# A change to a kernel

A Trainium2 kernel in raw Bass. Each change is traced through the code before it is run; then its result is given, and at the end why.

## The inputs

From the reference program:

~~~python
D_MODEL = 1024
BATCH = 1
SEQ = 1024
DEPTH = 2
DEC_BATCH = 8
DEC_SEQ = 16
PAST_LEN = 256
CHUNK = 64
N_EVEN = (DEPTH + 1) // 2
N_ODD = DEPTH // 2
EPS = 1e-6
F32 = jnp.float32
FOX_HEADS = 8
FOX_HEAD_DIM = 64
FOX_WIDTH = FOX_HEADS * FOX_HEAD_DIM
FOX_QBLOCK = 128
FOX_F_BIAS = 4.0
ML_HEADS = 4
ML_HEAD_DIM = 128
ML_WIDTH = ML_HEADS * ML_HEAD_DIM
ML_CONV = 4
ML_F_BIAS = 3.0
GLA_HEADS = 4
GLA_DK = 128
GLA_DV = 256
GLA_KW = GLA_HEADS * GLA_DK
GLA_VW = GLA_HEADS * GLA_DV
GLA_RANK = 16
GLA_TAU = 16.0
D_FF = 4 * D_MODEL
EVEN_SPLITS = (FOX_WIDTH, FOX_WIDTH, FOX_WIDTH, FOX_HEADS,
               2 * ML_WIDTH, ML_WIDTH, ML_WIDTH, ML_HEADS, ML_HEADS)
EVEN_IN = 3 * FOX_WIDTH + FOX_HEADS + 4 * ML_WIDTH + 2 * ML_HEADS
ODD_SPLITS = (GLA_KW, GLA_KW, GLA_VW, GLA_VW, GLA_RANK)
ODD_IN = 2 * GLA_KW + 2 * GLA_VW + GLA_RANK
kernel_name = "fox_mlstm_gla_streaming_step"
_drawn_inputs = setup_inputs
def setup_inputs(seed: int = 0) -> dict:
    key = jax.random.key(seed)
    ks = iter(jax.random.split(key, 32))
    def nrm(shape, scale=1.0):
        return jax.random.normal(next(ks), shape, F32) * scale
    D = D_MODEL
    return {
        "x_prompt": nrm((BATCH, SEQ, D)),
        "x_sample": nrm((DEC_BATCH, DEC_SEQ, D)),
        "cache_fox_k": nrm((N_EVEN, DEC_BATCH, PAST_LEN, FOX_HEADS, FOX_HEAD_DIM)),
        "cache_fox_v": nrm((N_EVEN, DEC_BATCH, PAST_LEN, FOX_HEADS, FOX_HEAD_DIM)),
        "cache_fox_logf": jax.nn.log_sigmoid(FOX_F_BIAS + nrm((N_EVEN, DEC_BATCH, PAST_LEN, FOX_HEADS))),
        "state_mlstm_c": nrm((N_EVEN, DEC_BATCH, ML_HEADS, ML_HEAD_DIM, ML_HEAD_DIM), 0.5),
        "state_mlstm_n": nrm((N_EVEN, DEC_BATCH, ML_HEADS, ML_HEAD_DIM), 0.5),
        "state_mlstm_m": nrm((N_EVEN, DEC_BATCH, ML_HEADS)),
        "state_mlstm_conv": nrm((N_EVEN, DEC_BATCH, ML_CONV - 1, 2 * ML_WIDTH)),
        "state_gla_s": nrm((N_ODD, DEC_BATCH, GLA_HEADS, GLA_DK, GLA_DV)),
        "norm_mix": 1.0 + nrm((DEPTH, D), 0.05),
        "norm_ffn": 1.0 + nrm((DEPTH, D), 0.05),
        "norm_final": 1.0 + nrm((D,), 0.05),
        "w_in_even": nrm((N_EVEN, D, EVEN_IN), D ** -0.5),
        "b_fox_f": FOX_F_BIAS + nrm((N_EVEN, FOX_HEADS), 0.5),
        "conv_w_ml": nrm((N_EVEN, ML_CONV, 2 * ML_WIDTH), ML_CONV ** -0.5),
        "conv_b_ml": nrm((N_EVEN, 2 * ML_WIDTH), 0.02),
        "b_ml_i": nrm((N_EVEN, ML_HEADS), 0.1),
        "b_ml_f": ML_F_BIAS + nrm((N_EVEN, ML_HEADS), 0.5),
        "g_ml": 1.0 + nrm((N_EVEN, ML_WIDTH), 0.05),
        "w_in_odd": nrm((N_ODD, D, ODD_IN), D ** -0.5),
        "w_gla_a2": nrm((N_ODD, GLA_RANK, GLA_KW), GLA_RANK ** -0.5),
        "b_gla_a": nrm((N_ODD, GLA_KW), 0.02),
        "g_gla": 1.0 + nrm((N_ODD, GLA_VW), 0.05),
        "w_out": nrm((DEPTH, D, D), D ** -0.5),
        "w_ff1": nrm((DEPTH, D, D_FF), D ** -0.5),
        "w_ff2": nrm((DEPTH, D_FF, D), D_FF ** -0.5),
    }
def setup_inputs(seed=0):
    import zlib
    import numpy as np
    out = dict(_drawn_inputs(seed))
    spreads = {}
    factors = {'cache_fox_logf': 2.783, 'b_gla_a': 5.824, 'g_gla': 3.23}
    for name, (base, spread) in spreads.items():
        noise = np.random.default_rng([zlib.crc32(name.encode()), seed]).standard_normal(out[name].shape)
        drawn = base * np.exp(spread * noise) if base else spread * noise
        out[name] = __import__('jax').numpy.asarray(drawn.astype(out[name].dtype))
    for name, factor in factors.items():
        out[name] = (out[name] * factor).astype(out[name].dtype)
    return out
~~~

## The kernel

This version passes the check below. Parts that the changes do not touch are left out, as marked.

~~~python
from contextlib import ExitStack
import numpy as np
import concourse.bass as bass
from concourse import mybir
F32 = mybir.dt.float32
F32R = mybir.dt.float32r
ALU = mybir.AluOpType
ACT = mybir.ActivationFunctionType
AX = mybir.AxisListType
P = 128
D = 1024
KC = D // P
SEQ, NSEQ, STEP, PAST = 1024, 8, 16, 256
T = SEQ + NSEQ * STEP
NT = T // P
PT = SEQ // P
GN = T // 3
FH, FD = 8, 64
MH, MD = 4, 128
GH, GK, GV = 4, 128, 256
TAPS = 4
FF = 4 * D
SLAB = 2048
COLS = 256
EPS = 1e-6
BIG = 1e30
TAU = 16.0
LEVELS = [64, 32, 16, 8, 4, 2, 1]
UNIT = 4672
UPAD = 3 + SEQ + NSEQ * (STEP + 3)
E_FQ, E_FK, E_FV, E_FF, E_MQK, E_MV, E_MO, E_MI, E_MF = 0, 512, 1024, 1536, 1544, 2568, 3080, 3592, 3596
O_GQ, O_GK, O_GV, O_GG, O_GA = 0, 512, 1024, 2048, 3072
C_ID, C_MQ, C_MC, C_MB, C_ONE, C_MW, C_IND, C_C16 = 0, 128, 256, 384, 512, 640, 880, 888
# ... lines 34 to 48 left out
    sel = np.zeros((P, 8, P), np.float32)
# ... lines 50 to 64 left out
def link(eng, sem, count, instruction):
    count[0] += 1
    instruction.then_inc(sem, 1)
    eng.wait_ge(sem, count[0])
def streaming_step(nc, i, o, scratch, park_mo, park_mv, park_gv, park_cb):
    ctx = ExitStack()
    with ctx:
        def sb(name, shape):
            return ctx.enter_context(nc.sbuf_tensor(name, shape, F32))
        def sem(name):
            return ctx.enter_context(nc.semaphore(name))
# ... lines 76 to 79 left out
        def span(start, end, of=pairs):
            q = start // (2 * UNIT)
            assert end <= (q + 1) * 2 * UNIT
            return of[q][:, start - q * 2 * UNIT:end - q * 2 * UNIT]
        raw = sb("raw", [P, 2, SLAB])
        at_split = -(-nc.sbuf_base // 32) * 32
        lend = sb("lend", [P, 4 * SLAB])
        split = nc.alloc_sbuf_tensor_at("split", [P, 2, 2, SLAB], F32R, offset=at_split)
        masks = sb("masks", [P, C_N])
        sel = sb("sel", [P, 8, P])
        spare = sb("spare", [P, 2048])
        glrow = sb("glrow", [P, T])
        small = sb("small", [P, 920])
# ... lines 93 to 98 stand in the diff
            used[0] += n
            assert used[0] <= 920
# ... lines 101 to 107 left out
        def mask(c, n=P):
            return masks[:, c:c + n]
        ident = mask(C_ID)
# ... lines 111 to 113 left out
        gbias = few(3)
        lfT = few(NT * 8).rearrange("p (n h) -> p n h", n=NT)
# ... lines 116 to 120 left out
        pe_stage, act_stage, dve_stage, pool_stage = (sem(n) for n in ("pe_stage", "act_stage", "dve_stage", "pool_stage"))
        dve_own, act_own, pool_own = sem("dve_own"), sem("act_own"), sem("pool_own")
        raw_in = [sem("raw_in0"), sem("raw_in1")]
        hi_ready, lo_ready, slab_begun = sem("hi_ready"), sem("lo_ready"), sem("slab_begun")
        const_in, sel_in, param_in, gate_in, later_in, level_in, ga_in = (
            sem(n) for n in ("const_in", "sel_in", "param_in", "gate_in", "later_in", "level_in", "ga_in"))
        gain_in = sem("gain_in")
        out_done = sem("out_done")
        parked = sem("parked")
        par_tr, par_ev = sem("par_tr"), sem("par_ev")
        sq_done, tr_ready, tr_taken, root_ready = (sem(n) for n in ("sq_done", "tr_ready", "tr_taken", "root_ready"))
        xs_ready, x_in = sem("xs_ready"), [sem(f"x_in{r}") for r in range(3)]
# ... lines 133 to 141 stand in the diff
        s_kt, s_kts, s_q, s_s, s_mx, s_p, s_pn, s_pt, s_pts, s_o, s_oev = (
            sem("s_" + n) for n in ("kt", "kts", "q", "s", "mx", "p", "pn", "pt", "pts", "o", "oev"))
        fn_in = [sem("fn_in0"), sem("fn_in1")]
# ... lines 145 to 153 left out
        piece_out = [sem(f"piece_out{r}") for r in range(3)]
        back_in = sem("back_in")
# ... lines 156 to 165 left out
        def columns(w, at):
            return w[:, at:at + COLS].rearrange("(k p) n -> p k n", p=P)
        def slabs_of(w, at, n):
# ... lines 169 to 177 stand in the diff
        HB = 512
        BLOCKS = FF // HB
        ODD = MLP0 + 4 * BLOCKS
# ... lines 181 to 183 left out
        GV0 = ODD + len(odd_slabs)
# ... lines 185 to 190 left out
        def hi_of(act, n, blk=0, free=False):
            act.wait_ge(raw_in[n % 2], raw_count(n) + blk * 32)
            if not free:
                act.wait_ge(slab_begun, blk * 4 + n)
            act.activation(split[:, n % 2, 0, :], raw[:, n % 2, :], ACT.Copy).then_inc(hi_ready, 1)
        def lo_of(pool, n, blk=0):
            pool.wait_ge(hi_ready, blk * 4 + (n + 1))
            pool.tensor_tensor(split[:, n % 2, 1, :], raw[:, n % 2, :], split[:, n % 2, 0, :], ALU.subtract).then_inc(lo_ready, 1)
# ... lines 199 to 204 left out
        def enter(eng, stage):
            for s in (pe_stage, act_stage, dve_stage, pool_stage):
                eng.wait_ge(s, stage)
# ... lines 208 to 215 stand in the diff
            return wide(k).rearrange("p (n d) -> p n d", n=NT)
# ... lines 217 to 223 left out
        MQ, MK, FK, FQ = fm(4), fm(5), fm(6), fm(7)
        FV, MO = tm(0, 512), fm(6)
# ... lines 226 to 345 left out
        def proj_fm(pe, bank, slab, c0, h):
            for k in range(KC):
                for q, (a, b) in enumerate(PASSES):
                    for n in range(3):
                        last = pe.matmul(ps[:, bank + n, 0:GN], weights(slab, a, k, c0, P),
                                         h[b][:, k, n * GN:(n + 1) * GN],
                                         start=(k == 0 and q == 0), stop=(k == KC - 1 and q == 2))
                        begin(last, c0 == 0 and k == 0 and q == 0 and n == 0)
            return last
        def proj_tm(pe, out, slab, h, n, first):
            for k in range(KC):
                for q, (a, b) in enumerate(PASSES):
                    last = pe.matmul(out, h[b][:, k, n * P:(n + 1) * P], weights(slab, a, k, 0, COLS),
                                     start=(k == 0 and q == 0), stop=(k == KC - 1 and q == 2))
                    begin(last, first and k == 0 and q == 0)
            return last
# ... lines 362 to 364 left out
        def as_groups(row):
            return row.rearrange("p (g t) -> p g t", g=3)
# ... lines 367 to 438 left out
                def pieces(j, bank, chunks):
                    half, n = j // NT, j % NT
                    for k in chunks:
                        for q, (a, b) in enumerate(PASSES):
                            one = pe.matmul(ps[:, bank, :], hid[b][:, k, n * P:(n + 1) * P],
                                            weights(base + 2 + half, a, k, 0, 512, 512),
                                            start=(k == 0 and q == 0), stop=(k == HC - 1 and q == 2))
                            begin(one, n == 0 and q == 0 and k == (0, HC - 1)[half])
                    return one
# ... lines 448 to 505 left out
        def mlp_dve(dve, layer, x, hid):
# ... lines 507 to 526 left out
            def final_tiles(add):
                for n in range(NT + 1):
# ... lines 529 to 538 left out
                    dve.scalar_tensor_tensor(out=unit(0, D, (m % 4) * D), in0=x[:, m], scalar=rstd[:, m:m + 1],
# ... lines 540 to 552 stand in the diff
        ecl = few(2 * 32).rearrange("p (r h b) -> p r h b", r=2, h=GH)
# ... lines 554 to 560 stand in the diff
        ident_r, mask_r = junk256_r[:, 0:P], junk256_r[:, P:2 * P]
        def head_rows(h):
            r = 64 * (h % 2)
# ... lines 564 to 570 stand in the diff
        def take(n):
            place[0] += n
            return span(place[0] - n, place[0])
        KIN = [take(1024) for _ in range(2)] + [lend[:, 3 * T + 1024 * r:3 * T + 1024 * (r + 1)] for r in range(2)]
# ... lines 575 to 614 left out
        RING = []
# ... lines 616 to 637 left out
        def sample(row):
            return row[:, SEQ:T].rearrange("p (b t) -> p b t", b=NSEQ)
        def starts(n):
            return slice(SEQ, T, STEP) if n else slice(0, SEQ, P)
        GATE_ST = (glrow[:, :], spare[:, 0:T])
        PIECE_ST = [spare[:, T + COLS * r:T + COLS * (r + 1)] for r in range(3)]
# ... lines 644 to 650 left out
        def _(sp):
            def place_of(n, chunk):
                return raw[:, n % 2, :].rearrange("p (k n) -> p k n", n=chunk)
            def load(n, src):
# ... lines 655 to 661 left out
                else:
                    sp.dma_start(place_of(n, COLS), src).then_inc(raw_in[n % 2], 16)
            def tokens_in(x):
                for g in range(3):
                    last = min(3 * g + 3, PT)
                    sp.dma_start(x[:, 3 * g:last], i["x_prompt"][0, 3 * g * P:last * P, :].rearrange("(n p) d -> p n d", p=P)
                                 ).then_inc(x_in[g], 16)
                    if g == 0:
                        sp.wait_ge(param_in, 16 * 6)
# ... lines 671 to 685 stand in the diff
                    tokens_in(tokens(2))
            def mlp(layer, base):
                w1 = i["w_ff1"][layer].rearrange("(k p) (b n) -> b p k n", p=P, n=COLS)
                w2 = i["w_ff2"][layer].rearrange("(b k p) n -> b p k n", p=P, k=HC)
                with sp.Fori(0, BLOCKS) as blk:
                    for j, w in ((0, w1), (1, w1), (2, w2), (3, w2)):
                        n = base + j
                        sp.wait_ge(lo_ready, blk * 4 + (n - 1))
                        src = w[bass.ds(blk * 2 + j, 1)] if j < 2 else w[bass.ds(blk, 1), :, :, (j - 2) * 512:(j - 1) * 512]
                        src = src.rearrange("o p k n -> (o p) k n")
                        sp.dma_start(place_of(n, COLS if j < 2 else 512), src).then_inc(raw_in[n % 2], 16)
            mlp(0, MLP0)
            for n, src in enumerate(odd_slabs):
                load(ODD + n, src)
                if ODD + n == OUT1 + 1:
# ... lines 701 to 708 left out
                    for g in range(3):
                        at = slice(3 * g * D, (3 * g + 3) * D)
                        sp.dma_start(wide(6)[:, at], scratch[:, at]).then_inc(x_in[g], 16)
            mlp(1, MLP1)
        @block.gpsimd
        def _(pool):
            outs, pown = [0], [0]
            def put(dst, src):
                outs[0] += 16
                pool.dma_start(dst, src).then_inc(out_done, 16)
            def gain(k):
# ... lines 720 to 726 stand in the diff
                pool.dma_start(mbefore[0:4, 1:9], i["state_mlstm_m"][0].rearrange("b h -> h b")).then_inc(gate_in, 16)
            pool.memset(mbefore[0:4, 0:1], 0.0)
# ... lines 729 to 739 left out
            def pieces_out(first):
                for j in range(first, first + NT):
                    pool.wait_ge(tmj_taken, j + 1)
                    pool.dma_start(piece_to(j), PIECE_ST[j % 3]).then_inc(piece_out[j % 3], 16)
# ... lines 744 to 806 stand in the diff
            pool.memset(QB[0], 0.0)
# ... lines 808 to 812 left out
            for b in range(NSEQ):
                if b >= 4:
# ... lines 815 to 820 stand in the diff
                               park_mv[n * P:(n + 1) * P].rearrange("p (h d) -> p h d", h=MH)).then_inc(back_in, 16)
            leave(pool, pool_stage)
            enter(pool, S_ML)
            pool.dma_start(fm(6), park_mo).then_inc(back_in, 16)
# ... lines 825 to 946 left out
        def _(pe):
# ... lines 948 to 959 left out
            def fm_jobs(jobs, base, before):
                for j in range(jobs):
                    if j % 2 == 0:
                        pe.wait_ge(lo_ready, base + j // 2 + 1)
# ... lines 964 to 1004 stand in the diff
                    w = min(512, width - c)
# ... lines 1006 to 1013 left out
            def probs(j):
# ... lines 1015 to 1018 left out
                for t in range(q + 1):
                    last = pe.transpose(ps[:, 4 + t // 4, (t % 4) * P:(t % 4 + 1) * P], PR[j % 2][:, t * P:(t + 1) * P], ident)
# ... lines 1021 to 1026 stand in the diff
                for t in range(q + 1):
                    last = pe.matmul(ps[:, 6 + j % 2, 0:FD], PTS[j % 2][:, t * P:(t + 1) * P], FV[:, t, h * FD:(h + 1) * FD],
# ... lines 1029 to 1069 left out
            def seq_scores(b):
# ... lines 1071 to 1079 left out
                pe.matmul(out[:, 256:384], ident, mask(C_MW + 112 - STEP * b), start=False, stop=True).then_inc(s_s, 1)
# ... lines 1081 to 1083 left out
            for b in range(NSEQ):
                if b + 1 < NSEQ:
                    seq_scores(b + 1)
                if b + 2 < NSEQ:
                    seq_keys(b + 2)
# ... lines 1089 to 1102 stand in the diff
            for n in range(PT):
                if n >= 1:
# ... lines 1105 to 1182 left out
            def gate_job(j, m):
                pe.wait_ge(fm_taken, 20 + j - 1)
# ... lines 1185 to 1191 left out
            pe.wait_ge(ga_in, 16)
# ... lines 1193 to 1199 stand in the diff
            leave(pe, pe_stage)
            enter(pe, S_GLA)
            pe.wait_ge(level_in, 16)
            def ring_ready(e):
                if e >= 4:
                    what, n, _ = RING[e - 4]
# ... lines 1206 to 1296 left out
        def _(act):
# ... lines 1298 to 1322 left out
            for j in range(20):
# ... lines 1324 to 1327 left out
                if j < KC:
# ... lines 1329 to 1336 left out
                    act.activation(conv_out(j)[:, 0:SEQ], u[:, 0:SEQ], ACT.Identity, scale=conv_w[:, 0, j:j + 1],
                                   bias=conv_b[:, j:j + 1])
                    act.activation(sample(conv_out(j)), conv_seq(j)[:, :, 0:STEP], ACT.Identity,
                                   scale=conv_w[:, 0, j:j + 1], bias=conv_b[:, j:j + 1]).then_inc(fm_taken, 1)
                elif j < 12:
                    act.activation(as_groups(FQ[:, j - 8]), group(j), ACT.Copy, scale=FD ** -0.5).then_inc(fm_taken, 1)
                elif j < 16:
                    act.activation(as_groups(FK[:, j - 12]), group(j), ACT.Copy).then_inc(fm_taken, 1)
                else:
                    if j >= 18:
                        act.wait_ge(row_out[j % 2], 16)
# ... lines 1348 to 1366 stand in the diff
                    act.wait_ge(f_s, PT * (h - 1))
                act.activation(KP[h % 2][0][r], FK[r, h // 2, 0:SEQ], ACT.Copy)
                act.activation(QP[h % 2][0][r], FQ[r, h // 2, 0:SEQ], ACT.Copy).then_inc(f_kh, 1)
            def high_sums(h):
# ... lines 1371 to 1396 stand in the diff
                    high_parts(h + 1)
                    high_sums(h + 1)
# ... lines 1399 to 1402 left out
                src = ps[:, 2 * (j % 2):2 * (j % 2) + 2, :].rearrange("p b k -> p (b k)")[:, 0:w]
# ... lines 1404 to 1581 left out
        def _(dve):
            own = [0]
            def after(ins):
                link(dve, dve_own, own, ins)
# ... lines 1586 to 1590 left out
            def conv(j):
                dve.wait_ge(fm_taken, j + 1)
                u, v = conv_in(j), conv_out(j)
                for tap in range(1, TAPS):
                    w = conv_w[:, tap, j:j + 1]
                    first = dve.scalar_tensor_tensor(out=v[:, 0:SEQ], in0=u[:, tap:tap + SEQ], scalar=w, in1=v[:, 0:SEQ],
# ... lines 1597 to 1602 left out
                dve.tensor_copy(convstate[:, j, 3:27].rearrange("p (b t) -> p b t", b=NSEQ),
                                conv_seq(j)[:, :, STEP:STEP + 3]).then_inc(conv_done, 1)
            for j in range(KC):
                conv(j)
            def pieces(first):
                for j in range(first, first + 4 * NT):
                    dve.wait_ge(tmj_ready, j + 1)
# ... lines 1610 to 1651 stand in the diff
                h, q = fox_jobs[j] if j < NJ else (0, 0)
                if j < NJ:
                    dve.wait_ge(f_s, j + 1)
                    top, negative = list(row_of(j))[:2]
                    src = ps[:, 2 * (j % 2):2 * (j % 2) + 2, :].rearrange("p b k -> p (b k)")[:, 0:(q + 1) * P]
                    own[0] += 1
                    dve.tensor_reduce(top, src, AX.X, ALU.max).then_inc(dve_own, 1)
# ... lines 1659 to 1674 left out
            def output(j, inverted):
                h, q = fox_jobs[j]
                dve.wait_ge(f_o, j + 1)
# ... lines 1678 to 1686 stand in the diff
                if j >= 1:
# ... lines 1688 to 1769 left out
            for h in range(MH):
# ... lines 1771 to 1780 left out
                for b in range(NSEQ):
                    e = b * STEP + STEP - 1
                    last = dve.scalar_tensor_tensor(out=CNS[:, b], in0=CNS[:, b], scalar=GB[:, h, e:e + 1],
                                                    in1=ps[:, 5 + b // 3, (b % 3) * 129:(b % 3 + 1) * 129],
                                                    op0=ALU.mult, op1=ALU.add)
                after(last)
# ... lines 1787 to 1793 stand in the diff
            after(dve.tensor_tensor(RD, RD, enmT.rearrange("p n h -> p (n h)"), ALU.max))
            after(dve.reciprocal(HSC, RD))
            after(dve.tensor_tensor(SSQ, SSQ, HSC, ALU.mult))
            after(dve.tensor_tensor(SSQ, SSQ, HSC, ALU.mult))
            dve.tensor_scalar(SSQ, SSQ, 1.0 / MD, EPS, ALU.mult, ALU.add).then_inc(h_mean, 1)
# ... lines 1799 to 1941 left out
~~~

## The check

Each version is built for the chip and then run in the instruction-level simulator with its race detector on. The run must end, and the outputs must be finite and agree with the reference within bounds. A version can fail by a data race, a semaphore race, a deadlock, NaN or inf, wrong values, a read of memory that it has not written, or a refusal by the build. The simulator fills memory that was never written with NaN and refuses most reads of bytes that still belong to an earlier tile.

## Change 1, to the kernel above

~~~diff
--- before.py
+++ after.py
@@ -93,6 +93,7 @@
         at_junk = -(-nc.sbuf_base // 32) * 32
         junk256 = sb("junk256", [P, GV])[:, :]
         junk256_r = nc.alloc_sbuf_tensor_at("junk256_r", [P, GV], F32R, offset=at_junk)
+        FKST = sb("key_rows", [P, 512])[:, :]
         ps = ctx.enter_context(nc.psum_tensor("ps", [P, 8, 512], F32))
         used = [0]
         def few(n):
@@ -133,9 +134,10 @@
         fm_ready, fm_taken, tmj_ready, tmj_taken, gate_ready = (
             sem(n) for n in ("fm_ready", "fm_taken", "tmj_ready", "tmj_taken", "gate_ready"))
         conv_ready, conv_done = sem("conv_ready"), sem("conv_done")
-        g_a, g_b, g_rows, g_tr, g_cols = (sem(n) for n in ("g_a", "g_b", "g_rows", "g_tr", "g_cols"))
+        g_raw, g_a, g_b, g_rows, g_tr, g_cols = (sem(n) for n in ("g_raw", "g_a", "g_b", "g_rows", "g_tr", "g_cols"))
         fkT_ready, fkT_taken = sem("fkT_ready"), sem("fkT_taken")
-        fk_out = [sem("fk_out0"), sem("fk_out1")]
+        fk_out = sem("fk_out")
+        fv_in = [sem("fv_in0"), sem("fv_in1")]
         row_out = [sem("row_out0"), sem("row_out1")]
         f_qz, f_kh, f_nh, f_s, f_mx, f_p, f_pt, f_pts, f_o, f_oev, f_ot = (
             sem(n) for n in ("f_qz", "f_kh", "f_nh", "f_s", "f_mx", "f_p", "f_pt", "f_pts", "f_o", "f_oev", "f_ot"))
@@ -169,9 +171,9 @@
             return [columns(w, at + COLS * c) for c in range(n)]
         we, wo_ = i["w_in_even"][0], i["w_in_odd"][0]
         first_slabs = slabs_of(we, E_MQK, 4) + slabs_of(we, E_FQ, 2) + slabs_of(we, E_FK, 2) + slabs_of(we, E_MO, 2)
+        GATES0 = len(first_slabs)
+        first_slabs += [((32, 8, E_FF), (0, 4, E_MI), (64, 4, E_MF))]
         first_slabs += slabs_of(we, E_FV, 2) + slabs_of(we, E_MV, 2)
-        GATES0 = len(first_slabs)
-        first_slabs += [((0, 8, E_FF), (32, 4, E_MI), (64, 4, E_MF))]
         OUT0 = len(first_slabs)
         first_slabs += slabs_of(i["w_out"][0], 0, 4)
         MLP0 = len(first_slabs)
@@ -208,8 +210,8 @@
         def leave(eng, s):
             eng.drain().then_inc(s, 1)
         block = ctx.enter_context(nc.Block())
-        (S_LOAD, S_NORM0, S_PROJ0, S_GATES, S_FOX, S_FOXS, S_ML, S_MLS, S_MLH, S_OUT0, S_FF0,
-         S_PROJ1, S_GLA, S_GLAS, S_OUT1, S_FF1) = range(16)
+        (S_LOAD, S_NORM0, S_PROJ0, S_FOX, S_FOXS, S_ML, S_MLS, S_MLH, S_OUT0, S_FF0,
+         S_PROJ1, S_GLA, S_GLAS, S_OUT1, S_FF1) = range(15)
         def wide(k):
             return span(k * UNIT, k * UNIT + NT * D)
         def tokens(k):
@@ -540,13 +542,12 @@
                                              in1=norm_parts(4)[2], op0=ALU.mult, op1=ALU.mult).then_inc(y_ready, 1)
             blocks(dve, body)
         base2 = 2 * UNIT
-        def scratch_row(n):
-            return span(base2 + n * T, base2 + (n + 1) * T)
-        RF, RI, RM, LF, LM, TF, TM_ = (scratch_row(n) for n in range(7))
-        FN = span(base2 + 2 * UNIT - T, base2 + 2 * UNIT)
-        BM, IB, MM = (lend[:, n * T:(n + 1) * T] for n in range(3))
-        GL, RESET = glrow[:, :], glrow[:, :]
-        ONES = spare[:, 0:SEQ]
+        F_LOG, F_TMP, F_SUM = spare[32:40, 0:T], glrow[32:40, :], sel.rearrange("p h t -> p (h t)")[32:40, :]
+        M_LOG, M_TMP = spare[0:4, 0:T], glrow[0:4, :]
+        I_PROMPT, I_SAMPLE = sel.rearrange("p h t -> p (h t)")[0:4, :], spare[0:4, 1920:2048]
+        BM_ALL, GL_ALL = glrow[:, :], lend[:, 0:T]
+        MM, BM, GL = M_LOG, BM_ALL[0:4], GL_ALL[0:4]
+        RESET = glrow[:, :]
         mbefore = few(9)
         enmT = few(NT * MH).rearrange("p (n h) -> p n h", n=NT)
         ibT = few(NT * MH).rearrange("p (n h) -> p n h", n=NT)
@@ -554,7 +555,7 @@
         osum = few(8)
         SSQ = few(NT * MH)
         otok = span(base2, base2 + 4096).rearrange("p (b f) -> p b f", b=PT)
-        FNROW = span(base2 + 4096, base2 + 5120)
+        FNROW = sel.rearrange("p h t -> p (h t)")
         KP = [[span(UNIT + 1024 * (2 * r + q), UNIT + 1024 * (2 * r + q + 1), pairs_r) for q in range(2)] for r in range(2)]
         split_row = split.rearrange("p a b n -> p (a b n)")
         QP = [[split_row[:, 3 * T + 1024 * (2 * r + q):3 * T + 1024 * (2 * r + q + 1)] for q in range(2)] for r in range(2)]
@@ -564,7 +565,6 @@
             return slice(r, r + 64), slice(64 - r, 65 - r)
         PR = [span(base2 + 6144 + 1024 * r, base2 + 7168 + 1024 * r) for r in range(2)]
         PTS = [spare[:, 1024 * r:1024 * (r + 1)] for r in range(2)]
-        FKST = [spare[:, 1024 + 512 * r:1536 + 512 * r] for r in range(2)]
         fox_jobs = [(h, q) for h in range(FH) for q in range(PT)]
         NJ = len(fox_jobs)
         place = [base2]
@@ -671,15 +671,23 @@
                 sp.dma_start(x[:, PT], i["x_sample"].rearrange("b t d -> (b t) d")).then_inc(x_in[2], 16)
             sp.dma_start(masks[:, :], i["c_masks"]).then_inc(const_in, 16)
             tokens_in(tokens(4))
-            sp.dma_start(sel.rearrange("p h t -> p (h t)"), i["c_sel"]).then_inc(sel_in, 16)
             for n, src in enumerate(first_slabs):
                 load(n, src)
-                if n == OUT0 + 1:
+                if n == GATES0 + 4:
                     for t in range(NT):
                         sp.wait_ge(fkT_taken, t + 1)
                         dst = o["p_fox_k"][0, 0, t * P:(t + 1) * P].rearrange("t h d -> t (h d)") if t < PT \
                             else o["s_fox_k"][0].rearrange("b t h d -> (b t) (h d)")
-                        sp.dma_start(dst, FKST[t % 2]).then_inc(fk_out[t % 2], 16)
+                        sp.dma_start(dst, FKST).then_inc(fk_out, 16)
+                if n == OUT0 + 1:
+                    for stage in (pe_stage, act_stage, dve_stage, pool_stage):
+                        sp.wait_ge(stage, S_FOX)
+                    for r in range(3):
+                        sp.wait_ge(piece_out[r], 16 * 2 * NT // 3)
+                    rows = o["p_fox_v"][0, 0].rearrange("(n p) h d -> p n (h d)", p=P)
+                    sp.dma_start(FV[:, 0:2], rows[:, 0:2]).then_inc(fv_in[0], 16)
+                    sp.dma_start(FV[:, 2:PT], rows[:, 2:PT]).then_inc(fv_in[1], 16)
+                    sp.dma_start(FV[:, PT], o["s_fox_v"][0].rearrange("b t h d -> (b t) (h d)")).then_inc(fv_in[1], 16)
                 if n == OUT0 + 2:
                     for stage in (pe_stage, act_stage, dve_stage, pool_stage):
                         sp.wait_ge(stage, S_OUT0)
@@ -720,7 +728,7 @@
                 pool.dma_start(norm_parts(k)[2], norms[k][3].partition_broadcast(P)).then_inc(gain_in, 16)
             gain(0)
             leave(pool, pool_stage)
-            pool.dma_start(gbias[0:8, 0:1], i["b_fox_f"].rearrange("o h -> h o")).then_inc(gate_in, 16)
+            pool.dma_start(gbias[32:40, 0:1], i["b_fox_f"].rearrange("o h -> h o")).then_inc(gate_in, 16)
             pool.dma_start(gbias[0:4, 1:2], i["b_ml_i"].rearrange("o h -> h o")).then_inc(gate_in, 16)
             pool.dma_start(gbias[0:4, 2:3], i["b_ml_f"].rearrange("o h -> h o")).then_inc(gate_in, 16)
             with nc.allow_non_contiguous_dma(reason="32 values"):
@@ -744,63 +752,60 @@
             def all_pieces_out(n):
                 for r in range(3):
                     pool.wait_ge(piece_out[r], 16 * (n // 3))
+            def sums_row(h):
+                pool.dma_start(FNROW[head_rows(h)[1]], F_SUM[h:h + 1, :]).then_inc(fn_in[h % 2], 16)
             enter(pool, S_PROJ0)
             for r in range(3):
                 last = pool.memset(conv_in(r)[:, 0:3], 0.0)
             last.then_inc(conv_ready, 1)
-            for m in range(1, GATES0):
+            for m in range(1, OUT0 - 1):
                 lo_of(pool, m + 1)
                 if m in (8, 9):
                     for c in (2 * m - 16, 2 * m - 15):
                         pool.wait_ge(fm_taken, 16 + c + 1)
                         pool.dma_start(park_mo[:, c], GATE_ST[c % 2]).then_inc(row_out[c % 2], 16)
-                elif m >= 10:
-                    pieces_out(NT * (m - 10))
-            pool.wait_ge(row_out[0], 32)
-            pool.wait_ge(row_out[1], 32)
-            all_pieces_out(4 * NT)
+                elif m > GATES0:
+                    pieces_out(NT * (m - GATES0 - 1))
+            pieces_out(3 * NT)
+            pool.wait_ge(g_rows, 1)
+            with nc.allow_non_contiguous_dma(reason="36 values"):
+                put(o["p_mlstm_m"][0].rearrange("o h -> h o"), MM[:, SEQ - 1:SEQ])
+                put(o["s_mlstm_m"][0].rearrange("b h -> h b"), MM[:, SEQ + STEP - 1:T:STEP])
+            sums_row(0)
+            sums_row(1)
             leave(pool, pool_stage)
-            enter(pool, S_GATES)
-            pool.dma_start(FV[:, 0:PT], o["p_fox_v"][0, 0].rearrange("(n p) h d -> p n (h d)", p=P)).then_inc(back_in, 16)
-            pool.dma_start(FV[:, PT], o["s_fox_v"][0].rearrange("b t h d -> (b t) (h d)")).then_inc(back_in, 16)
-            for r in range(2):
-                own_rows, row = head_rows(r)
-                other = head_rows(1 - r)[0]
-                for q in range(2):
-                    pool.memset(KP[r][q][other].bitcast(F32), 0.0)
-                    link(pool, pool_own, pown, pool.memset(QP[r][q][other].bitcast(F32), 0.0))
-                pool.memset(QP[r][0][row].bitcast(F32), 1.0)
-            def low_parts(h):
+            def low_part(two, src, h):
                 r = head_rows(h)[0]
-                pool.wait_ge(f_kh, h + 1)
-                for two, src in ((KP[h % 2], FK), (QP[h % 2], FQ)):
-                    pool.tensor_tensor(two[1][r], src[r, h // 2, 0:SEQ], two[0][r], ALU.subtract)
+                return pool.tensor_tensor(two[1][r], src[r, h // 2, 0:SEQ], two[0][r], ALU.subtract)
             def low_sums(h):
                 row = head_rows(h)[1]
                 pool.wait_ge(f_nh, h + 1)
+                pool.wait_ge(f_qz, h + 1)
                 k = KP[h % 2]
                 pool.tensor_tensor(k[1][row], FNROW[row], k[0][row], ALU.subtract).then_inc(f_qz, 1)
-            low_parts(0)
-            low_parts(1)
-            pool.wait_ge(g_cols, 1)
+            def clear_other(r, part_):
+                return pool.memset(QP[r][part_][head_rows(1 - r)[0]].bitcast(F32), 0.0)
+            def minus_row(r):
+                return pool.memset(QP[r][0][head_rows(r)[1]].bitcast(F32), -1.0)
+            enter(pool, S_FOX)
+            link(pool, pool_own, pown, clear_other(0, 0))
+            minus_row(0)
+            pool.wait_ge(f_kh, 1)
+            low_part(QP[0], FQ, 0).then_inc(f_qz, 1)
+            clear_other(1, 1)
+            link(pool, pool_own, pown, clear_other(1, 0))
+            minus_row(1)
             put(o["p_fox_logf"][0, 0].rearrange("(n p) h -> p n h", p=P), lfT[:, 0:PT])
             put(o["s_fox_logf"][0].rearrange("b t h -> (b t) h"), lfT[:, PT])
-            pool.wait_ge(g_rows, 1)
-            with nc.allow_non_contiguous_dma(reason="36 values"):
-                put(o["p_mlstm_m"][0].rearrange("o h -> h o"), MM[0:4, SEQ - 1:SEQ])
-                put(o["s_mlstm_m"][0].rearrange("b h -> h b"), MM[0:4, SEQ + STEP - 1:T:STEP])
-            leave(pool, pool_stage)
-            enter(pool, S_FOX)
-            def sums_row(h):
-                pool.dma_start(FNROW[head_rows(h)[1]], FN[h:h + 1, 0:SEQ]).then_inc(fn_in[h % 2], 16)
-            sums_row(0)
-            sums_row(1)
-            for h in range(FH):
-                if h >= 2:
-                    low_parts(h)
+            pool.wait_ge(f_qz, 2)
+            sums_row(2)
+            for h in range(1, FH):
+                pool.wait_ge(f_kh, h + 1)
+                low_part(KP[h % 2], FK, h)
+                low_part(QP[h % 2], FQ, h)
                 low_sums(h)
                 if h + 2 < FH:
-                    pool.wait_ge(f_qz, h + 1)
+                    pool.wait_ge(f_qz, h + 2)
                     sums_row(h + 2)
             leave(pool, pool_stage)
             enter(pool, S_FOXS)
@@ -815,6 +820,8 @@
                     pool.wait_ge(s_o, b - 3)
                 for buf, src in ((KIN, i["cache_fox_k"]), (VIN, i["cache_fox_v"])):
                     pool.dma_start(buf[b % 4], src[0, b].rearrange("(j p) h d -> p j (h d)", p=P)).then_inc(slot_moved[b % 4], 16)
+            pool.dma_start(sel.rearrange("p h t -> p (h t)"), i["c_sel"]).then_inc(sel_in, 16)
+            all_pieces_out(4 * NT)
             pool.memset(MV[:, :, :, 128:129], 1.0)
             for n in range(NT):
                 pool.dma_start(MV[:, n, :, 0:128],
@@ -964,41 +971,46 @@
                     if j >= 2:
                         pe.wait_ge(fm_taken, before + j - 1)
                     proj_fm(pe, 3 * (j % 2), base + j // 2, (j % 2) * P, h).then_inc(fm_ready, 1)
-            def tm_jobs(slabs, base, before):
-                for j in range(slabs * NT):
-                    if j % NT == 0:
-                        pe.wait_ge(lo_ready, base + j // NT + 1)
-                    if j >= 2:
-                        pe.wait_ge(tmj_taken, before + j - 1)
-                    proj_tm(pe, ps[:, 6 + j % 2, 0:COLS], base + j // NT, h, j % NT, j % NT == 0).then_inc(tmj_ready, 1)
-            fm_jobs(20, 0, 0)
-            tm_jobs(4, 10, 0)
-            pe.wait_ge(lo_ready, GATES0 + 1)
-            pe.wait_ge(sel_in, 16)
-            pe.wait_ge(fm_taken, 20)
-            proj_fm(pe, 0, GATES0, 0, h).then_inc(gate_ready, 1)
-            pe.wait_ge(tmj_taken, 4 * NT)
-            leave(pe, pe_stage)
-            enter(pe, S_GATES)
-            for n in range(NT):
+            def tm_job(j, slab, n, before):
+                if n == 0:
+                    pe.wait_ge(lo_ready, slab + 1)
+                if j >= 2:
+                    pe.wait_ge(tmj_taken, before + j - 1)
+                proj_tm(pe, ps[:, 6 + j % 2, 0:COLS], slab, h, n, n == 0).then_inc(tmj_ready, 1)
+            def keys_turn(n):
+                if n == 0:
+                    pe.wait_ge(fm_taken, 20)
                 if n >= 2:
                     pe.wait_ge(fkT_taken, n - 1)
                 for c in range(4):
                     last = pe.transpose(ps[:, 4 + n % 2, c * P:(c + 1) * P], FK[:, c, n * P:(n + 1) * P], ident)
                 last.then_inc(fkT_ready, 1)
-            pe.wait_ge(g_rows, 1)
-            for n in range(NT):
-                pe.transpose(ps[:, 0, n * 8:(n + 1) * 8], LF[0:8, n * P:(n + 1) * P], ident[0:8, 0:8])
-                pe.transpose(ps[:, 0, 72 + n * 4:76 + n * 4], IB[0:4, n * P:(n + 1) * P], ident[0:4, 0:4])
-                last = pe.transpose(ps[:, 0, 108 + n * 4:112 + n * 4], MM[0:4, n * P:(n + 1) * P], ident[0:4, 0:4])
-            last.then_inc(g_tr, 1)
+            def rows_turn():
+                pe.wait_ge(g_rows, 1)
+                for n in range(NT):
+                    t = slice(n * P, (n + 1) * P)
+                    i_row = I_PROMPT[:, t] if n < PT else I_SAMPLE
+                    pe.transpose(ps[:, 1, n * 8:(n + 1) * 8], F_LOG[:, t], ident[32:40, 32:40])
+                    pe.transpose(ps[:, 0, 72 + n * 4:76 + n * 4], i_row, ident[0:4, 0:4])
+                    last = pe.transpose(ps[:, 0, 108 + n * 4:112 + n * 4], MM[:, t], ident[0:4, 0:4])
+                last.then_inc(g_tr, 1)
+            fm_jobs(20, 0, 0)
+            pe.wait_ge(lo_ready, GATES0 + 1)
+            pe.wait_ge(fm_taken, 19)
+            proj_fm(pe, 0, GATES0, 0, h).then_inc(gate_ready, 1)
+            for j in range(4 * NT):
+                tm_job(j, GATES0 + 1 + j // NT, j % NT, 0)
+                if j % 2 == 0 and 4 <= j <= 20:
+                    keys_turn(j // 2 - 2)
+                if j == 21:
+                    rows_turn()
+            pe.wait_ge(tmj_taken, 4 * NT)
             leave(pe, pe_stage)
             enter(pe, S_FOX)
-            pe.wait_ge(back_in, 32)
             def scores(j):
                 h, q = fox_jobs[j]
                 width = (q + 1) * P
-                pe.wait_ge(f_qz, h + 1)
+                pe.wait_ge(f_qz, h + 2)
                 if j >= 2:
                     pe.wait_ge(f_p, j - 1)
                 for c in range(0, width, 512):
@@ -1021,6 +1033,10 @@
                 last.then_inc(f_pt, 1)
             def values(j):
                 h, q = fox_jobs[j]
+                if j == 0:
+                    pe.wait_ge(fv_in[0], 16)
+                if j == 2:
+                    pe.wait_ge(fv_in[1], 32)
                 pe.wait_ge(f_pts, j + 1)
                 if j >= 2:
                     pe.wait_ge(f_oev, j - 1)
@@ -1089,14 +1105,15 @@
                 seq_out(b)
             leave(pe, pe_stage)
             enter(pe, S_ML)
-            pe.wait_ge(back_in, 32 + 16 * NT)
+            pe.wait_ge(sel_in, 16)
+            pe.wait_ge(back_in, 16 * NT)
             def ml_inputs(n):
                 t = slice(n * P, (n + 1) * P)
                 for h in range(MH):
-                    last = pe.matmul(ps[:, 0, h * P:(h + 1) * P], sel[:, h, :], BM[:, t], start=True, stop=True)
+                    last = pe.matmul(ps[:, 0, h * P:(h + 1) * P], sel[:, h, :], BM_ALL[:, t], start=True, stop=True)
                 last.then_inc(m_b, 1)
                 for h in range(MH):
-                    pe.matmul(ps[:, 1, h * P:(h + 1) * P], sel[:, h, :], GL[:, t], start=True, stop=True)
+                    pe.matmul(ps[:, 1, h * P:(h + 1) * P], sel[:, h, :], GL_ALL[:, t], start=True, stop=True)
                     pe.matmul(ps[:, 2, h * P:(h + 1) * P], MK[:, h, t], MQ[:, h, t], start=True, stop=True)
                     last = pe.transpose(ps[:, 3, h * P:(h + 1) * P], MK[:, h, t], ident)
                 last.then_inc(m_in, 1)
@@ -1193,7 +1210,8 @@
             for m in range(4):
                 gate_job(5 + 2 * m, m)
                 feature_job(6 + 2 * m, GATES1 + 3 + m // 2, m % 2 * P)
-            tm_jobs(4, GV0, 4 * NT)
+            for j in range(4 * NT):
+                tm_job(j, GV0 + j // NT, j % NT, 4 * NT)
             for j in range(13, 21):
                 feature_job(j, GG0 + (j - 13) // 2, (j - 13) % 2 * P)
             pe.wait_ge(tmj_taken, 8 * NT)
@@ -1348,19 +1366,49 @@
                     act.activation(as_groups(GATE_ST[j % 2]), group(j), ACT.Sigmoid).then_inc(fm_taken, 1)
                 if 1 <= j <= KC:
                     silu(j - 1)
-            for m in range(10, GATES0):
-                hi_of(act, m + 1)
+            def keys_out(n):
+                act.wait_ge(fkT_ready, n + 1)
+                if n >= 1:
+                    act.wait_ge(fk_out, 16 * n)
+                act.activation(FKST, ps[:, 4 + n % 2, :], ACT.Copy).then_inc(fkT_taken, 1)
+            hi_of(act, GATES0 + 1)
             act.wait_ge(gate_ready, 1)
             act.wait_ge(gate_in, 64)
-            for g, (row, m) in enumerate(((RF, 8), (RI, 4), (RM, 4))):
-                act.activation(as_groups(row)[0:m], ps[32 * g:32 * g + m, 0:3, 0:GN], ACT.Identity, bias=gbias[0:m, g:g + 1])
+            act.wait_ge(row_out[0], 32)
+            act.wait_ge(row_out[1], 32)
+            act.preload_act_table_set("natural_log_exp_and_others")
+            act.activation(as_groups(M_LOG), ps[64:68, 0:3, 0:GN], ACT.Identity, bias=gbias[0:4, 2:3])
+            act.activation(as_groups(F_LOG), ps[32:40, 0:3, 0:GN], ACT.Identity, bias=gbias[32:40, 0:1]).then_inc(g_raw, 1)
+            act.activation(I_PROMPT[:, 0:2 * GN].rearrange("p (g t) -> p g t", g=2), ps[0:4, 0:2, 0:GN], ACT.Identity,
+                           bias=gbias[0:4, 1:2])
+            act.activation(I_PROMPT[:, 2 * GN:SEQ], ps[0:4, 2, 0:256], ACT.Identity, bias=gbias[0:4, 1:2])
+            act.activation(I_SAMPLE, ps[0:4, 2, 256:384], ACT.Identity, bias=gbias[0:4, 1:2]).then_inc(g_raw, 1)
+            for j in range(4 * NT):
+                if j % NT == 0 and j < 3 * NT:
+                    hi_of(act, GATES0 + 2 + j // NT)
+                act.wait_ge(tmj_ready, j + 1)
+                if j >= 3:
+                    act.wait_ge(piece_out[j % 3], 16 * (j // 3))
+                act.activation(PIECE_ST[j % 3], ps[:, 6 + j % 2, 0:COLS], ACT.Copy).then_inc(tmj_taken, 1)
+                if j == 1:
+                    act.wait_ge(g_a, 1)
+                    link(act, act_own, own, act.activation(M_TMP, M_TMP, ACT.Exp))
+                    act.activation(M_TMP, M_TMP, ACT.Ln, bias=1.0).then_inc(g_b, 1)
+                if j == 3:
+                    act.wait_ge(g_a, 2)
+                    link(act, act_own, own, act.activation(F_TMP, F_TMP, ACT.Exp))
+                    act.activation(F_TMP, F_TMP, ACT.Ln, bias=1.0).then_inc(g_b, 1)
+                if j % 2 == 0 and 4 <= j <= 20:
+                    keys_out(j // 2 - 2)
+                if j == 22:
+                    act.wait_ge(g_tr, 1)
+                    act.activation(lfT.rearrange("p n h -> p (n h)"), ps[:, 1, 0:72], ACT.Copy)
+                    act.activation(ibT.rearrange("p n h -> p (n h)"), ps[:, 0, 72:108], ACT.Copy)
+                    act.activation(enmT.rearrange("p n h -> p (n h)"), ps[:, 0, 108:144], ACT.Exp, scale=-1.0).then_inc(g_cols, 1)
+            act.activation(ident_r, ident, ACT.Copy)
+            act.activation(mask_r, mask(C_MQ), ACT.Copy)
             leave(act, act_stage)
-            enter(act, S_GATES)
-            def keys_out(n):
-                act.wait_ge(fkT_ready, n + 1)
-                if n >= 2:
-                    act.wait_ge(fk_out[n % 2], 16 * (n // 2))
-                act.activation(FKST[n % 2], ps[:, 4 + n % 2, :], ACT.Copy).then_inc(fkT_taken, 1)
+            enter(act, S_FOX)
             def high_parts(h):
                 r, row = head_rows(h)
                 if h >= 2:
@@ -1371,26 +1419,9 @@
                 row = head_rows(h)[1]
                 act.wait_ge(fn_in[h % 2], 16 * (h // 2 + 1))
                 act.activation(KP[h % 2][0][row], FNROW[row], ACT.Copy).then_inc(f_nh, 1)
-            keys_out(0)
-            keys_out(1)
-            act.wait_ge(g_a, 1)
-            act.activation(TF[0:8, :], TF[0:8, :], ACT.Exp)
-            link(act, act_own, own, act.activation(TM_[0:4, :], TM_[0:4, :], ACT.Exp))
-            act.activation(TF[0:8, :], TF[0:8, :], ACT.Ln, bias=1.0)
-            act.activation(TM_[0:4, :], TM_[0:4, :], ACT.Ln, bias=1.0).then_inc(g_b, 1)
             high_parts(0)
+            high_sums(0)
             high_parts(1)
-            for n in range(2, NT):
-                keys_out(n)
-            act.wait_ge(g_tr, 1)
-            act.activation(lfT.rearrange("p n h -> p (n h)"), ps[:, 0, 0:72], ACT.Copy)
-            act.activation(ibT.rearrange("p n h -> p (n h)"), ps[:, 0, 72:108], ACT.Copy)
-            act.activation(enmT.rearrange("p n h -> p (n h)"), ps[:, 0, 108:144], ACT.Exp, scale=-1.0).then_inc(g_cols, 1)
-            leave(act, act_stage)
-            enter(act, S_FOX)
-            act.activation(ident_r, ident, ACT.Copy)
-            act.activation(mask_r, mask(C_MQ), ACT.Copy)
-            high_sums(0)
             high_sums(1)
             for j, (h, q) in enumerate(fox_jobs):
                 if q == 2 and 1 <= h < FH - 1:
@@ -1610,42 +1641,43 @@
                     if j >= 3:
                         dve.wait_ge(piece_out[j % 3], 16 * (j // 3))
                     dve.tensor_copy(PIECE_ST[j % 3], ps[:, 6 + j % 2, 0:COLS]).then_inc(tmj_taken, 1)
-            pieces(0)
-            leave(dve, dve_stage)
-            enter(dve, S_GATES)
-            dve.scalar_tensor_tensor(out=TF[0:8, :], in0=RF[0:8, :], scalar=-1.0, in1=RF[0:8, :], op0=ALU.mult, op1=ALU.min)
-            dve.scalar_tensor_tensor(out=TM_[0:4, :], in0=RM[0:4, :], scalar=-1.0, in1=RM[0:4, :], op0=ALU.mult,
-                                     op1=ALU.min).then_inc(g_a, 1)
-            for row in (FN, BM, IB, MM):
-                dve.memset(row, 0.0)
-            dve.memset(ONES, 1.0)
-            after(dve.memset(RESET, 1.0))
-            dve.memset(RESET[:, starts(0)], 0.0)
-            after(dve.memset(RESET[:, starts(1)], 0.0))
+            runs = [(slice(0, SEQ), mbefore[0:4, 0:1])]
+            runs += [(slice(SEQ + b * STEP, SEQ + (b + 1) * STEP), mbefore[0:4, 1 + b:2 + b]) for b in range(NSEQ)]
+            def i_run(b):
+                return I_SAMPLE[:, (b - 1) * STEP:b * STEP] if b else I_PROMPT
+            dve.wait_ge(g_raw, 1)
+            dve.scalar_tensor_tensor(out=M_TMP, in0=M_LOG, scalar=-1.0, in1=M_LOG, op0=ALU.mult, op1=ALU.min).then_inc(g_a, 1)
+            dve.scalar_tensor_tensor(out=F_TMP, in0=F_LOG, scalar=-1.0, in1=F_LOG, op0=ALU.mult, op1=ALU.min).then_inc(g_a, 1)
             dve.wait_ge(gate_in, 64)
             dve.wait_ge(g_b, 1)
-            dve.scalar_tensor_tensor(out=LF[0:8, :], in0=RF[0:8, :], scalar=0.0, in1=TF[0:8, :], op0=ALU.min, op1=ALU.subtract)
-            after(dve.scalar_tensor_tensor(out=LM[0:4, :], in0=RM[0:4, :], scalar=0.0, in1=TM_[0:4, :], op0=ALU.min,
-                                           op1=ALU.subtract))
-            dve.tensor_tensor_scan(FN[0:8, 0:SEQ], ONES[0:8, :], LF[0:8, 0:SEQ], 0.0, ALU.mult, ALU.subtract)
-            B_ = TF
-            after(dve.tensor_tensor_scan(B_[0:4, :], RESET[0:4, :], LM[0:4, :], 0.0, ALU.mult, ALU.add))
-            after(dve.tensor_copy(TM_[0:4, :], RI[0:4, :]))
-            after(dve.tensor_tensor(IB[0:4, :], RI[0:4, :], B_[0:4, :], ALU.subtract))
-            for cols, m0 in ((slice(0, 1), mbefore[0:4, 0:1]), (slice(SEQ, T, STEP), mbefore[0:4, 1:9])):
-                after(dve.tensor_tensor(RM[0:4, cols], LM[0:4, cols], m0, ALU.add))
-                after(dve.tensor_tensor(TM_[0:4, cols], RM[0:4, cols], RI[0:4, cols], ALU.max))
-                after(dve.memset(LM[0:4, cols], -BIG))
-            after(dve.tensor_tensor_scan(MM[0:4, :], LM[0:4, :], TM_[0:4, :], 0.0, ALU.add, ALU.max))
-            after(dve.tensor_tensor(BM[0:4, :], B_[0:4, :], MM[0:4, :], ALU.subtract))
-            after(dve.memset(GL, 0.0))
-            after(dve.tensor_copy(GL[0:4, 0:P], BM[0:4, 0:P]))
-            dve.tensor_tensor(GL[0:4, P:SEQ].rearrange("p (n t) -> p n t", t=P), BM[0:4, P:SEQ].rearrange("p (n t) -> p n t", t=P),
-                              MM[0:4, P - 1:SEQ - 1:P].unsqueeze(2).broadcast_to([4, PT - 1, P]), ALU.add)
-            dve.tensor_tensor(sample(GL)[0:4], sample(BM)[0:4],
-                              mbefore[0:4, 1:9].unsqueeze(2).broadcast_to([4, NSEQ, STEP]), ALU.add).then_inc(g_rows, 1)
+            after(dve.scalar_tensor_tensor(out=M_LOG, in0=M_LOG, scalar=0.0, in1=M_TMP, op0=ALU.min, op1=ALU.subtract))
+            B_ = M_TMP
+            for t in [slice(n * P, (n + 1) * P) for n in range(PT)] + [t for t, _ in runs[1:]]:
+                last = dve.tensor_tensor_scan(B_[:, t], M_LOG[:, t], M_LOG[:, t], 0.0, ALU.add, ALU.min)
+            after(last)
+            dve.wait_ge(g_raw, 2)
+            for b, (t, m0) in enumerate(runs):
+                last = dve.tensor_tensor_scan(MM[:, t], M_LOG[:, t], i_run(b), m0, ALU.add, ALU.max)
+            after(last)
+            dve.tensor_tensor(I_PROMPT, I_PROMPT, B_[:, 0:SEQ], ALU.subtract)
+            after(dve.tensor_tensor(I_SAMPLE, I_SAMPLE, B_[:, SEQ:T], ALU.subtract))
+            dve.tensor_tensor(BM, B_, MM, ALU.subtract)
+            dve.wait_ge(g_b, 2)
+            after(dve.scalar_tensor_tensor(out=F_LOG, in0=F_LOG, scalar=0.0, in1=F_TMP, op0=ALU.min, op1=ALU.subtract))
+            dve.tensor_tensor_scan(F_SUM, F_LOG[:, 0:SEQ], F_LOG[:, 0:SEQ], 0.0, ALU.add, ALU.min).then_inc(g_rows, 1)
             leave(dve, dve_stage)
             enter(dve, S_FOX)
+            k0, (rows0, row0) = KP[0], head_rows(0)
+            dve.memset(QP[0][1][head_rows(1)[0]].bitcast(F32), 0.0)
+            dve.wait_ge(f_kh, 1)
+            dve.tensor_tensor(k0[1][rows0], FK[rows0, 0, 0:SEQ], k0[0][rows0], ALU.subtract)
+            dve.wait_ge(f_nh, 1)
+            dve.tensor_tensor(k0[1][row0], FNROW[row0], k0[0][row0], ALU.subtract).then_inc(f_qz, 1)
+            def state_rows():
+                dve.tensor_copy(GL[:, 0:P], BM[:, 0:P])
+                dve.tensor_tensor(GL[:, P:SEQ].rearrange("p (n t) -> p n t", t=P), BM[:, P:SEQ].rearrange("p (n t) -> p n t", t=P),
+                                  MM[:, P - 1:SEQ - 1:P].unsqueeze(2).broadcast_to([4, PT - 1, P]), ALU.add)
+                return dve.tensor_tensor(sample(GL), sample(BM), mbefore[0:4, 1:9].unsqueeze(2).broadcast_to([4, NSEQ, STEP]), ALU.add)
             def row_of(j):
                 return (stat[:, c + j % 4:c + 1 + j % 4] for c in (16, 4, 8, 12))
             def biggest(j, inverse_too):
@@ -1678,9 +1710,12 @@
                 dve.wait_ge(dve_own, inverted)
                 dve.tensor_scalar(otok[:, q, h * FD:(h + 1) * FD], ps[:, 6 + j % 2, 0:FD], list(row_of(j))[3], None,
                                   ALU.mult).then_inc(f_oev, 1)
-            dve.wait_ge(fk_out[0], 16 * 5)
-            dve.wait_ge(fk_out[1], 16 * 4)
+            dve.wait_ge(fk_out, 16 * NT)
+            dve.wait_ge(out_done, 16 * 2)
+            for r in range(3):
+                dve.wait_ge(piece_out[r], 16 * 4 * NT // 3)
             biggest(0, False)
+            after(state_rows())
             for j in range(NJ):
                 inverted = biggest(j + 1, j >= 1)
                 probs_out(j)
@@ -1787,7 +1822,7 @@
                 dve.tensor_copy(NNEW[:, 0:32].rearrange("p (b h) -> p b h", h=MH)[:, :, h:h + 1], CNS[:, :, 128:129]).then_inc(c_cn, 1)
             leave(dve, dve_stage)
             enter(dve, S_MLH)
-            dve.wait_ge(back_in, 32 + 16 * NT + 16)
+            dve.wait_ge(back_in, 16 * NT + 16)
             den4 = NUM[:, :, :, 128:129].rearrange("p n h o -> p (n h) o")
             RD3 = RD.unsqueeze(2)
             after(dve.scalar_tensor_tensor(out=RD3, in0=den4, scalar=-1.0, in1=den4, op0=ALU.mult, op1=ALU.max))
~~~

### Trace

1. Hunks in order.
 - FKST: a new 512-column tile, leaving `spare`.
 - Semaphores: adds `g_raw`, `fv_in[2]` and a single `fk_out`.
 - `GATES0` moves to slab 10, and the fox gates use columns 32:40.
 - `S_GATES` goes.
 - Gate rows move to `spare`, `glrow` and `sel`; BM to `glrow`; GL to `lend[:, 0:T]`; FNROW to `sel`.
 - sp: `c_sel` load removed, keys stored at slab 14, FV loaded at slab 16.
 - Pool: bias at rows 32:40, new piece loop, MM puts, QP clears, `sel` load in S_FOXS.
 - PE: key and row transposes interleaved with banks 6/7; waits on `f_qz`, `fv_in`, `sel_in`, `back_in` change.
 - Act: gate evacuation, pieces, Exp/Ln.
 - DVE: scans, head 0 low parts, `state_rows`.

2. Slab order. Slabs are 0..9 features, 10 gates, 11,12 FV, 13,14 MV, so OUT0 = 15. Act calls `hi_of(act, GATES0 + 1)` = 11, then 12, 13, 14 at j = 0, 9, 18. Pool's `range(1, OUT0 - 1)` gives `lo_of` 2..14. Slab 10 is even, as 14 was, so it keeps raw slot 0. The body of `raw_count` is left out.

3. Can this pipeline lock? `hi_of(12)` needs slab 11 begun, which needs `lo_of(11)` at pool m = 10. At m = 11 Pool runs `lo_of(12)` before `pieces_out(0)`. PE job 9 needs `lo_ready` 13, already given. Job 18 needs `lo_ready` 14, from m = 12, after pieces 0..8 that act has taken. Last trip: job 27 needs `lo_of(14)` at m = 13, whose `hi_of(14)` is act j = 18. It advances.

4. Keys. PE `keys_turn(n)` follows job 2n+4, and act's `keys_out(n)` follows piece 2n+4. `keys_turn(2)` waits `fkT_taken` 1, produced at act j = 4. `keys_out(1)` waits `fk_out` 16. The sp loop issues that after load 14; the body of `load` is left out, but a lower-part wait for slab 12 is met at pool m = 11. The last is n = 8 at j = 20. Each store completes before FKST is rewritten, so the one semaphore cannot be filled by a later store.

5. PSUM. Gates use banks 0-2 after `fm_taken` 19 (job 18 consumed), while act may still read banks 3-5 of job 19. Keys use 4/5 after `fm_taken` 20. `rows_turn` writes banks 0/1 after `g_rows`, which follows `g_raw` 2. F_LOG transposes come from row tile 32 and go to bank 1; the others come from row tile 0 and go to bank 0. The Trainium skill's PSUM page warns about different row tiles meeting in one bank; the separate banks avoid that.

6. Buffers of the gate rows. Act waits `row_out` 32 and 32 before overwriting both GATE_ST buffers. PIECE_ST covers 1152..1919 and I_SAMPLE starts at 1920. I_PROMPT gets 768 + 256 columns and I_SAMPLE 128, totalling T. F operands all start at partition 32, and the bias is loaded there. `mbefore`'s memset precedes the Pool's departure from S_NORM0, which DVE's S_PROJ0 entry needs.

7. Mathematics. Log gates are nonpositive, so `ALU.add, ALU.min` with the same row twice yields the cumulative sum. B_ restarts every 128 prompt columns and at each sample, matching the old `starts`. The MM scan starts from `m0`, so its first value is max(log f + m0, i), as before. `after(last)` separates B_ from the in-place MM scan. BM overwrites B_ after both I subtractions. F_SUM is now positive-signed where FN was negated, and `minus_row` supplies -1.0.

8. FNROW for odd heads is `sel` row 0, also I_PROMPT row 0. Can `sums_row(1)` overwrite it during PE's transpose? Pool first runs `pieces_out(3 * NT)`, needing `tmj_taken` 36. PE issues job 35 after `rows_turn`, and act passes `g_tr` at j = 22. So the transposes have completed. F_SUM rows 32:40 touch neither row 0 nor row 64.

9. `f_qz`. Pool's QP[0] low part gives 1 and DVE's `k0` gives 2, either order; every wait wants at least 2. `low_sums(1)` waits for 2 before adding the third. Head 7 reaches 9, which `scores` wants as h + 2. `sums_row(2)` waits for 2, covering DVE's FNROW read and, through `f_nh`, act's. `sums_row(7)` follows `f_qz` 7, head 5's read.

10. KP's other rows are no longer zeroed. QP[0] and QP[1], both parts, are zero there except the -1 row of part 0, and KP writes that row in both parts. The products vanish if KP's old bytes are finite. KP lies at columns UNIT..UNIT+4095, which appears to be inside the nine-tile h area; h's definition is left out.

11. BM_ALL rows beyond 0:4 hold sigmoid output or logarithms. GL_ALL rows hold slab 14's high weights, slot 0. Both are finite, and `sel` zeros remove them. QP starts at 3T, clear of GL. `sel` is reloaded in S_FOXS, and PE waits `sel_in` in S_ML. An earlier `sel` use in unseen lines cannot be settled.

12. FV. sp waits `piece_out[r]` 96: 18 pieces, six per buffer. Piece 18 can only be issued after act has waited for 96, so later pieces cannot stand in. All four engines have left S_PROJ0, so h is free. Jobs 0 and 1 need FV 0 and 1; job 2 waits `fv_in[1]` 32. MV loads follow `all_pieces_out(4 * NT)`, 192 each.

13. MM lives in `spare`, which PTS overwrites. DVE waits `fk_out`, `out_done` 32 and `piece_out` 192, then runs `after(state_rows())` before `probs_out(0)`. Does `out_done` 32 mean the MM puts? Pool issues the two logf puts on `out_done` with no `wait_ge` on it in between. The Trainium skill's DMA page says an intermediate value does not name which transfer landed, so by the count alone this wait stays in doubt.

14. Weighing that against the checker: all four puts are on the one Pool queue. The printed code has the same shape in `back_in`: two FV loads and NT MV loads, then `fm(6)` issued in S_ML while PE waits for the FV and MV count alone, and that version passes. This suggests that same-queue increments are taken in order. It is not proof, so the wait stays the main doubt. The small MM puts are issued well before the logf ones, so values should hold.

15. `back_in` loses 32 in both remaining waits, matching the two removed loads. `stage` numbers drop by one from `S_FOX` on. tmj counts stay 36 and 72.

16. Space. Eight units 149504, raw 16384, lend 32768, sel 4096, spare 8192, glrow 4608, small 3680, junk 1024: 220256 bytes, plus masks of at least 3552 and FKST 2048, about 225856 of 229376. C_N and any reservation are unseen, so this remains a modest risk.

17. Weighing: no certain fault is found. The riskiest new access is PTS overwriting MM, closed by `dve.wait_ge(out_done, 16 * 2)` if Pool-queue increments keep order. Behind it come a semaphore race on that line and space. The forecast is a pass.

Verdict before the run: it passes the check (chance of passing: 70 in 100).

### Result

The version read memory that it had not written, or went out of bounds.

~~~text
RuntimeError: Attempt to read data for sbuf tensor lend (id: 15) accessed memory that's potentially conflicting with
  - split_53 (line 87, 
~~~

## Trying a fix

The message refuses a read of `lend` because its bytes are held by `split_53`, the F32R tensor of line 87 placed over `lend`; the rest of that line is cut. Change 1 sets `GL_ALL` to `lend[:, 0:T]`, and `ml_inputs` reads all 128 partitions. `state_rows` writes only partitions 0 to 3 through `lend`. The others still hold slab 14's high weights, written through `split`. Step 11 judged them finite and masked, but ownership is refused before any multiplication. The old code cleared whole tiles first. A repair must write every row through `lend` before the four gate rows, after all engines leave S_PROJ0; the start of `state_rows` does that and serves any reader. `BM_ALL` needs none: `glrow` has its own storage and was written on every partition.

~~~diff
--- before.py
+++ after.py
@@ -1675,4 +1675,5 @@
             dve.tensor_tensor(k0[1][row0], FNROW[row0], k0[0][row0], ALU.subtract).then_inc(f_qz, 1)
             def state_rows():
+                after(dve.memset(GL_ALL, 0.0))
                 dve.tensor_copy(GL[:, 0:P], BM[:, 0:P])
                 dve.tensor_tensor(GL[:, P:SEQ].rearrange("p (n t) -> p n t", t=P), BM[:, P:SEQ].rearrange("p (n t) -> p n t", t=P),
~~~

The memset gives all of `GL_ALL` to `lend`, and its linked wait orders it before the gate-row writes. Slab 14's last readers have drained by then, and QP begins at 3T, clear of these bytes. The extra `dve_own` count goes through `after`. No space is added. The main risk is a fault that the refusal hid, such as the `out_done` wait or wrong values in a later stage. A pass is likelier than not. Chance of passing: 76 in 100.

The patched version passed the check.

The run confirms that clearing `GL_ALL` through `lend` cures the refused read; the patched version was not run on a chip. It adds no wait between engines; it puts back one of the full clears that the change removed, as one DVE write with its own wait. "A repair must write every row" is too strong: both operands of the GL matmul could be cut to rows 0:4, if `sel[:, h, :]` selects only there (lines left out; not run). Nor must such a write come after all engines leave S_PROJ0: it has to follow only the last readers of slab 14's high weights. The `out_done` wait did not fail here.

## Why change 1 failed

The rule comes from the stated check and the message: a tensor's name does not cover bytes last written under another name that shares them, however a later product uses them. Before the change GL was `glrow`, cleared whole by `after(dve.memset(GL, 0.0))`, and BM in `lend` was cleared by the `for row in (FN, BM, IB, MM)` loop. On a chip the unrepaired values would likely be unharmed (not run): the stale rows are finite weights, which `sel` likely multiplies by zero.

The trace in hindsight. Step 11 went wrong: "GL_ALL rows hold slab 14's high weights, slot 0. Both are finite, and `sel` zeros remove them." It named the bytes and their last writer, then judged arithmetic alone, without asking under which name they were written. The allocations around `at_split` and the removed memsets showed the mismatch before the run.

Step 14 kept step 13's doubt open, but its suggestion that same-queue increments are taken in order does not follow from the passing `back_in` wait. Increments that a wait does not count are safe when ordered after the wait or after the increments it counts. The shared queue does not by itself order the logf puts' increments after the MM puts' increments, since a DMA's packets may be spread over engines that are not ordered among themselves. The patched version keeps `dve.wait_ge(out_done, 16 * 2)` and passes the simulator, which is no proof for a chip.

Step 16 compared its sum with 229376 bytes and called "any reservation" unseen, although the Trainium skill's SBUF page states a 16 KiB descriptor scratch; the builder nevertheless accepted the version.

To carry over. When a buffer moves onto bytes that another tensor shares, compare the bytes written under the new name with all the bytes that its readers take; zero weights do not excuse the rest before this checker.
